# Decoder layer: gated feed-forwards, recurrent heads, convolution, cross-attention, cached states

A Trainium2 kernel in Tile, and a series of changes to it. Each change is traced through the code, then its result is given.

The activations stay in SBUF as sixteen `xs` tiles of 128 features by 320 tokens, and weights stream through `fetch` into high and low halves that `mm3` multiplies with three matmuls. Four phases run in turn: a feed-forward, a mixer of eight recurrent heads and eight convolution groups, a cross-attention, and a second feed-forward, each with its own SBUF pool beside the `const` and `main` pools. Long matmul strips call `tick`, which pumps generators in `queues` so that their short steps are traced between the matmuls of the strips. PSUM is eight banks, four under `acc` for the long matmuls and four under `sm` for the generators and other short ones. The scheduler orders accesses to each tile in code order and gives a slot at the first write from the slots of that tag that are free.

## The inputs

The reference program's inputs, by name, type and shape:

~~~text
x_prompt: float32 [1, 256, 2048]
x_sample: float32 [8, 8, 2048]
mem_prompt: float32 [1, 256, 2048]
state_hgrn: float32 [1, 8, 8, 128, 128]
state_conv: float32 [1, 8, 30, 1024]
cache_mem_k: float32 [1, 8, 256, 4, 128]
cache_mem_v: float32 [1, 8, 256, 4, 128]
norm_ffn1: float32 [1, 2048]
ffn1_w_gate: float32 [1, 2048, 5632]
ffn1_w_up: float32 [1, 2048, 5632]
ffn1_w_down: float32 [1, 5632, 2048]
norm_mix: float32 [1, 2048]
w_in: float32 [1, 2048, 6144]
hgrn_lb: float32 [2, 1024]
hgrn_gnorm: float32 [1, 128]
conv_w: float32 [1, 31, 1024]
conv_b: float32 [1, 1024]
conv_ln_g: float32 [1, 1024]
conv_ln_b: float32 [1, 1024]
w_out: float32 [1, 2048, 2048]
norm_xattn: float32 [1, 2048]
norm_mem: float32 [1, 2048]
xattn_wq: float32 [1, 2048, 512]
xattn_wk: float32 [1, 2048, 512]
xattn_wv: float32 [1, 2048, 512]
xattn_wo: float32 [1, 512, 2048]
norm_ffn2: float32 [1, 2048]
ffn2_w_gate: float32 [1, 2048, 5632]
ffn2_w_up: float32 [1, 2048, 5632]
ffn2_w_down: float32 [1, 5632, 2048]
norm_final: float32 [2048]
~~~

## The kernel

This version passes the check below.

~~~python
import dataclasses
import numpy as np
import concourse.bacc as bacc
import concourse.bass as bass
import concourse.tile as tile
from concourse import bass_utils, mybir
F32 = mybir.dt.float32
F32R = mybir.dt.float32r
U8 = mybir.dt.uint8
AF = mybir.ActivationFunctionType
ALU = mybir.AluOpType
AX = mybir.AxisListType
P = 128
DM = 2048
KT = DM // P
FF = 5632
FT = FF // P
NP = 256
NS = 64
T = NP + NS
NSEQ = 8
TS = 8
NH = 8
NC = 8
TAPS = 31
PAD = TAPS - 1
USEQ = PAD + TS
UW = PAD + NP + NSEQ * USEQ
XH = 4
MEM = 256
EPS = 1e-6
PARTS = [8, 8, 8, 8, 8, 4]
LEVELS = [(0, T), (1, T), (2, T), (4, T), (8, NP), (16, NP), (32, NP)]
V_NORM = {"ffn1": 0, "mix": 16, "xattn": 32, "mem": 48, "ffn2": 64, "final": 80}
V_LB = 96
V_GN = 112
V_CB = 113
V_LG = 121
V_LBIAS = 129
V_CW = 137
V_TOT = V_CW + TAPS * NC
G_TOT = 2 * 3 * FT + 8 + 48 + 16 + 4 + 4
def mixer_order():
    order = [("c", 0), ("c", 1)]
    for h in range(NH):
        order.append(("h", h))
        if h + 2 < NC:
            order.append(("c", h + 2))
    return order
def restride(ap, offset, dims):
    base = ap.ap
    return dataclasses.replace(ap, offset=ap.offset + offset, ap=[list(base[0])] + [list(d) for d in dims])
def hymba(tc, A, O):
    nc = tc.nc
    count = [0]
    def tl(pool, shape, dt, tag, bufs):
        count[0] += 1
        return pool.tile(shape, dt, tag=tag, name=f"{tag}_{count[0]}", bufs=bufs)
    def after(ins, first):
        tc.add_manual_dep(
            ins.ins,
            first.ins.name,
            mybir.DependencyInfo(mybir.DependencyClass.NoSync, mybir.DependencyReason.DATA),
            reason="accumulation",
        )
    with (
        tc.tile_pool(name="const", bufs=1) as cp,
        tc.tile_pool(name="main", bufs=1) as mp,
        tc.tile_pool(name="psum", bufs=1, space=bass.MemoryType.PSUM) as pp,
    ):
        def phase(name):
            return tc.tile_pool(name=name, bufs=1, reuse_waits="tile")
        def acc():
            return tl(pp, [P, 512], F32, "acc", 4)
        def sm():
            return tl(pp, [P, 512], F32, "sm", 4)
        vec = cp.tile([P, V_TOT], F32, name="vec")
        xs = [cp.tile([P, T], F32, name=f"x{k}") for k in range(KT)]
        ones = cp.tile([P, P], F32, name="ones")
        ident = cp.tile([P, P], F32, name="ident")
        eps = cp.tile([P, 1], F32, name="eps")
        msk = cp.tile([P, len(LEVELS), T], U8, name="msk")
        vmask = cp.tile([P, NSEQ], F32, name="vmask")
        at = [cp.tile([P, T], F32, name=f"at{i}") for i in range(2)]
        lb = cp.tile([P, NH], F32, name="lb")
        oml = cp.tile([P, NH], F32, name="oml")
        noml = cp.tile([P, NH], F32, name="noml")
        kT = cp.tile([P, XH, MEM], F32, name="kT")
        vM = cp.tile([P, 2, 512], F32, name="vM")
        def norm(name, k):
            c = V_NORM[name] + k
            return vec[:, c : c + 1]
        def split(hi, lo, src):
            nc.scalar.copy(hi, src)
            nc.vector.tensor_tensor(lo, src, hi.bitcast(F32), ALU.subtract)
        def pair(tag, w=T):
            return (tl(mp, [P, w], F32R, tag + "h", 16), tl(mp, [P, w], F32R, tag + "l", 16))
        fetched = [0]
        units = []
        upos = [0]
        def fetch():
            with tc.high_priority():
                raw = tl(mp, [P, 1024], F32, "raw", 3)
                g, u = divmod(fetched[0], 2)
                nc.sync.dma_start(raw, A["w"][g, :, u * 1024 : (u + 1) * 1024])
                hi = tl(mp, [P, 1024], F32R, "whi", 4)
                lo = tl(mp, [P, 1024], F32R, "wlo", 4)
                split(hi, lo, raw)
                units.append((hi, lo))
            fetched[0] += 1
        def unit():
            while fetched[0] < 2 * G_TOT and fetched[0] < upos[0] + 4:
                fetch()
            u = units[upos[0]]
            units[upos[0]] = None
            upos[0] += 1
            return u
        queues = []
        def pump():
            for q in queues:
                for _ in range(q["rate"]):
                    while q["jobs"]:
                        try:
                            next(q["jobs"][0])
                            break
                        except StopIteration:
                            q["jobs"].pop(0)
        def drain():
            while any(q["jobs"] for q in queues):
                pump()
            queues.clear()
        mms = [0]
        pace = [4]
        def tick(n):
            mms[0] += n
            if mms[0] >= pace[0]:
                mms[0] -= pace[0]
                pump()
        def mm3(out, w, kk, xh, xl, first, last):
            hi = w[0][:, kk * P : (kk + 1) * P]
            lo = w[1][:, kk * P : (kk + 1) * P]
            nc.tensor.matmul(out, hi, xh, start=first, stop=False)
            nc.tensor.matmul(out, hi, xl, start=False, stop=False)
            nc.tensor.matmul(out, lo, xh, start=False, stop=last)
            tick(1)
        def strip(xg, ps):
            for half in range(2):
                w = unit()
                for kk in range(8):
                    k = half * 8 + kk
                    mm3(ps, w, kk, *xg[k], k == 0, k == KT - 1)
        def root(r, ps, n):
            nc.scalar.activation(r, ps, AF.Ln, bias=eps, scale=1.0 / n)
            nc.scalar.activation(r, r, AF.Exp, scale=-0.5)
        class Stat:
            def __init__(self):
                self.total = tl(mp, [P, T], F32, "ssq", 1)
                self.n = 0
            def add(self, x):
                if self.n == 0:
                    nc.scalar.activation(self.total, x, AF.Square)
                else:
                    s = tl(mp, [P, T], F32, "sq", 2)
                    nc.scalar.activation(s, x, AF.Square)
                    if self.n < KT - 1:
                        nc.gpsimd.tensor_tensor(self.total, self.total, s, ALU.add)
                    else:
                        self.last = s
                self.n += 1
            def rstd(self):
                ps = sm()
                nc.tensor.matmul(ps[:, :T], ones, self.total, start=True, stop=False)
                nc.tensor.matmul(ps[:, :T], ones, self.last, start=False, stop=True)
                r = tl(mp, [P, T], F32, "r", 1)
                root(r, ps[:, :T], DM)
                return r
        def scaled_split(k, name):
            h, l = pair("xg")
            nc.scalar.activation(h, xs[k], AF.Copy, scale=norm(name, k))
            nc.vector.scalar_tensor_tensor(l, xs[k], norm(name, k), h.bitcast(F32), ALU.mult, ALU.subtract)
            return h, l
        def ffn(pool, xg, r, done):
            for pi, np_ in enumerate(PARTS):
                last_part = pi == len(PARTS) - 1
                hs = []
                for _ in range(np_):
                    pg = acc()
                    strip(xg, pg[:, :T])
                    t = tl(pool, [P, T], F32, "fa", 2)
                    nc.vector.tensor_tensor(t, pg[:, :T], r, ALU.mult)
                    nc.scalar.activation(t, t, AF.Silu)
                    nc.vector.tensor_tensor(t, t, r, ALU.mult)
                    pu = acc()
                    strip(xg, pu[:, :T])
                    hp = pair("h")
                    h = tl(pool, [P, T], F32, "fb", 2)
                    nc.vector.tensor_tensor(h, pu[:, :T], t, ALU.mult)
                    split(*hp, h)
                    hs.append(hp)
                w = None
                for n in range(KT):
                    if n * np_ % 8 == 0:
                        w = unit()
                    ps = acc()
                    for kk in range(np_):
                        mm3(ps[:, :T], w, n * np_ % 8 + kk, *hs[kk], kk == 0, kk == np_ - 1)
                    nc.vector.scalar_tensor_tensor(xs[n], ps[:, :T], 0.5, xs[n], ALU.mult, ALU.add)
                    if last_part:
                        done(n)
        nc.sync.dma_start(vec, A["vec"])
        for k in range(4):
            nc.sync.dma_start(xs[k], A["x"][k])
        fetch()
        for k in range(4, KT):
            nc.sync.dma_start(xs[k], A["x"][k])
        nc.gpsimd.memset(ones, 1.0)
        nc.gpsimd.memset(eps, EPS)
        with phase("ffn1") as fp:
            xg = [scaled_split(k, "ffn1") for k in range(KT)]
            stat = Stat()
            for k in range(KT):
                stat.add(xs[k])
            r = stat.rstd()
            nc.sync.dma_start(ident, A["ident"])
            nc.sync.dma_start(vmask, A["vmask"])
            for i0 in range(0, len(LEVELS), 3):
                i1 = min(i0 + 3, len(LEVELS))
                t = tl(fp, [P, 3, T], F32, "t4k", 2)
                nc.sync.dma_start(t[:, : i1 - i0], A["msk"][:, i0:i1, :])
                nc.vector.tensor_copy(msk[:, i0:i1, :], t[:, : i1 - i0])
            nc.gpsimd.memset(at[0], 0.0)
            nc.gpsimd.memset(at[1], 0.0)
            l0 = vec[:, V_LB : V_LB + NH]
            l1 = vec[:, V_LB + NH : V_LB + 2 * NH]
            lmax = cp.tile([P, NH], F32, name="lmax")
            le0 = cp.tile([P, NH], F32, name="le0")
            le1 = cp.tile([P, NH], F32, name="le1")
            nc.vector.tensor_tensor(lmax, l0, l1, ALU.max)
            nc.vector.tensor_tensor(le0, l0, lmax, ALU.subtract)
            nc.vector.tensor_tensor(le1, l1, lmax, ALU.subtract)
            nc.scalar.activation(le0, le0, AF.Exp)
            nc.scalar.activation(le1, le1, AF.Exp)
            nc.vector.tensor_tensor(le1, le0, le1, ALU.add)
            nc.vector.reciprocal(le1, le1)
            nc.vector.tensor_tensor(lb, le0, le1, ALU.mult)
            nc.vector.tensor_scalar(oml, lb, -1.0, 1.0, ALU.mult, ALU.add)
            nc.vector.tensor_scalar(noml, lb, 1.0, None, ALU.subtract)
            mtot = tl(fp, [P, 1024], F32, "mtot", 1)
            for g in range(4):
                m = tl(fp, [P, 1024], F32, "t4k", 2)
                nc.sync.dma_start(m, A["mem"][:, g, :])
                if g == 0:
                    nc.scalar.activation(mtot, m, AF.Square)
                else:
                    nc.scalar.activation(m, m, AF.Square)
                    nc.gpsimd.tensor_tensor(mtot, mtot, m, ALU.add)
            nc.gpsimd.tensor_tensor(mtot[:, :512], mtot[:, :512], mtot[:, 512:], ALU.add)
            nc.gpsimd.tensor_tensor(mtot[:, :MEM], mtot[:, :MEM], mtot[:, MEM:512], ALU.add)
            ps = sm()
            nc.tensor.matmul(ps[:, :MEM], ones, mtot[:, :MEM], start=True, stop=True)
            rmem = cp.tile([P, MEM], F32, name="rmem")
            root(rmem, ps[:, :MEM], DM)
            stat1 = Stat()
            ffn(fp, xg, r, lambda n: stat1.add(xs[n]))
        with phase("mixer") as wk:
            def tmp(tag, bufs=2, w=T):
                return tl(wk, [P, w], F32, tag, bufs)
            def mem_proj():
                pv = [acc() for _ in range(2)]
                for k in range(KT):
                    if k % 4 == 0:
                        m = tl(wk, [P, 4, MEM], F32, "t4", 4)
                        nc.sync.dma_start(m.rearrange("p a b -> p (a b)"), A["mem"][:, k // 4, :])
                    mx = m[:, k % 4, :]
                    nc.vector.scalar_tensor_tensor(mx, mx, norm("mem", k), rmem, ALU.mult, ALU.mult)
                    mh, ml = pair("h", MEM)
                    split(mh, ml, mx)
                    if k % 2 == 0:
                        w = unit()
                    b = slice(k % 2 * 512, k % 2 * 512 + 512)
                    for mt in range(2):
                        a = slice(mt * P, (mt + 1) * P)
                        nc.tensor.matmul(pv[mt], mh[:, a], w[0][:, b], start=k == 0, stop=False)
                        nc.tensor.matmul(pv[mt], mh[:, a], w[1][:, b], start=False, stop=False)
                        nc.tensor.matmul(pv[mt], ml[:, a], w[0][:, b], start=False, stop=k == KT - 1)
                        tick(2)
                return pv
            r = stat1.rstd()
            pv = mem_proj()
            for mt in range(2):
                nc.scalar.copy(vM[:, mt, :], pv[mt])
            nc.sync.dma_start(O["mv"], vM)
            xg = []
            for k in range(KT):
                t = tmp("gt")
                nc.vector.scalar_tensor_tensor(t, xs[k], norm("mix", k), r, ALU.mult, ALU.mult)
                hp = pair("xg")
                split(*hp, t)
                xg.append(hp)
            dws = [None] * NC
            csum = []
            oc = [None] * KT
            def conv_in(c):
                u = tl(wk, [P, UW], F32, "u", 2)
                nc.gpsimd.memset(u[:, :PAD], 0.0)
                nc.sync.dma_start(u[:, PAD + NP :], A["conv"][c])
                pa, pb = acc(), acc()
                strip(xg, pa[:, :T])
                strip(xg, pb[:, :T])
                us = u[:, PAD + NP :].rearrange("p (s j) -> p s j", j=USEQ)
                sg = tmp("sg", 2)
                nc.scalar.activation(sg, pb[:, :T], AF.Sigmoid)
                nc.vector.tensor_tensor(u[:, PAD : PAD + NP], pa[:, :NP], sg[:, :NP], ALU.mult)
                nc.vector.tensor_tensor(
                    us[:, :, PAD:],
                    pa[:, NP:T].rearrange("p (s j) -> p s j", j=TS),
                    sg[:, NP:].rearrange("p (s j) -> p s j", j=TS),
                    ALU.mult,
                )
                nc.sync.dma_start(O["conv"][c], u[:, NP:])
                return u, us
            def conv_taps(c, u, us):
                dw = tl(wk, [P, T], F32, "dw", NC)
                ds = dw[:, NP:].rearrange("p (s j) -> p s j", j=TS)
                cb = vec[:, V_CB + c : V_CB + c + 1]
                for j in range(TAPS):
                    cw = vec[:, V_CW + j * NC + c : V_CW + j * NC + c + 1]
                    if j == 0:
                        nc.vector.tensor_scalar(dw[:, :NP], u[:, :NP], cw, cb, ALU.mult, ALU.add)
                        nc.vector.tensor_scalar(ds, us[:, :, :TS], cw, cb, ALU.mult, ALU.add)
                    else:
                        nc.vector.scalar_tensor_tensor(dw[:, :NP], u[:, j : j + NP], cw, dw[:, :NP], ALU.mult, ALU.add)
                        nc.vector.scalar_tensor_tensor(ds, us[:, :, j : j + TS], cw, ds, ALU.mult, ALU.add)
                    yield
                dws[c] = dw
                if c == 0:
                    csum.append(tmp("csum", 1))
                    nc.gpsimd.tensor_copy(csum[0], dw)
                else:
                    nc.gpsimd.tensor_tensor(csum[0], csum[0], dw, ALU.add)
            def conv_norm():
                ps = sm()
                nc.tensor.matmul(ps[:, :T], ones, csum[0], start=True, stop=True)
                mu = tmp("mu", 1)
                nc.scalar.mul(mu, ps[:, :T], 1.0 / (NC * P))
                vs = tmp("csum", 1)
                yield
                for c in range(NC):
                    nc.vector.tensor_tensor(dws[c], dws[c], mu, ALU.subtract)
                    if c == 0:
                        nc.scalar.activation(vs, dws[c], AF.Square)
                    else:
                        s = tl(mp, [P, T], F32, "sq", 2)
                        nc.scalar.activation(s, dws[c], AF.Square)
                        nc.gpsimd.tensor_tensor(vs, vs, s, ALU.add)
                    yield
                ps = sm()
                nc.tensor.matmul(ps[:, :T], ones, vs, start=True, stop=True)
                rs = tmp("mu", 1)
                root(rs, ps[:, :T], NC * P)
                yield
                for c in range(NC):
                    nc.vector.tensor_tensor(dws[c], dws[c], rs, ALU.mult)
                    nc.scalar.activation(
                        dws[c],
                        dws[c],
                        AF.Silu,
                        bias=vec[:, V_LBIAS + c : V_LBIAS + c + 1],
                        scale=vec[:, V_LG + c : V_LG + c + 1],
                    )
                    oc[NH + c] = pair("h")
                    split(*oc[NH + c], dws[c])
                    yield
            def head_in(h):
                s0 = tl(wk, [P, NSEQ, P], F32, "t4", 4)
                nc.sync.dma_start(s0, A["s0"][h])
                pf = acc()
                strip(xg, pf[:, :T])
                f = tmp("f")
                nc.scalar.activation(f, pf[:, :T], AF.Sigmoid)
                qk = tl(wk, [P, 2 * T], F32, "qk", 2)
                q, k = qk[:, :T], qk[:, T:]
                nc.gpsimd.tensor_scalar(k, f, noml[:, h : h + 1], oml[:, h : h + 1], ALU.mult, ALU.add)
                nc.gpsimd.tensor_scalar(f, f, oml[:, h : h + 1], lb[:, h : h + 1], ALU.mult, ALU.add)
                pq = acc()
                strip(xg, pq[:, :T])
                sg = tmp("sg", 2)
                nc.scalar.activation(sg, pq[:, :T], AF.Sigmoid)
                nc.vector.tensor_tensor(q, pq[:, :T], sg, ALU.mult)
                pi = acc()
                strip(xg, pi[:, :T])
                vT = tmp("vT")
                nc.scalar.copy(vT, pi[:, :T])
                pg = acc()
                strip(xg, pg[:, :T])
                gt = tmp("gt")
                nc.scalar.activation(gt, pg[:, :T], AF.Sigmoid)
                nc.vector.scalar_tensor_tensor(gt, pg[:, :T], vec[:, V_GN : V_GN + 1], gt, ALU.mult, ALU.mult)
                return s0, f, qk, vT, gt
            def to_tokens(src, tag, bufs):
                ps = sm()
                for b, t0 in enumerate((0, P, T - P)):
                    nc.tensor.transpose(ps[:, b * P : (b + 1) * P], src[:, t0 : t0 + P], ident)
                out = tl(wk, [P, 3, P], F32, tag, bufs)
                nc.scalar.copy(out.rearrange("p a b -> p (a b)"), ps[:, : 3 * P])
                return out
            def head(h, s0, f, qk, vT, gt):
                q, k = qk[:, :T], qk[:, T:]
                a = at[h % 2]
                fall = tmp("fall", 2)
                fp = f
                foff = 0
                vt = None
                for i, (H, w) in enumerate(LEVELS):
                    g = sm()
                    for b in range(2):
                        s = slice(b * P, (b + 1) * P)
                        nc.tensor.matmul(g[:, s], k[:, s], q[:, s], start=True, stop=True)
                    if w == T:
                        nc.tensor.matmul(g[:, NP:T], k[:, T - P :], q[:, NP:], start=True, stop=True)
                    if H == 0:
                        nc.vector.tensor_tensor(q, q, f, ALU.mult)
                    else:
                        nb = w // (2 * H)
                        dst = restride(qk, H, [[T - H, 2], [2 * H, nb], [1, H]])
                        mul = restride(fp, 0, [[1, 2], [2, nb], [0, H]])
                        nc.vector.tensor_tensor(dst, dst, mul, ALU.mult)
                        nf = fall[:, foff : foff + nb]
                        nc.vector.tensor_tensor(nf, restride(fp, 0, [[2, nb]]), restride(fp, 1, [[2, nb]]), ALU.mult)
                        if H == 4:
                            f8 = foff + NP // 8
                        fp = nf
                        foff += nb
                    nc.vector.copy_predicated(a[:, :w], msk[:, i, :w], g[:, :w])
                    if i == 1:
                        vt = to_tokens(vT, "vt", 2)
                    yield
                f64 = foff - NP // 64
                ket = to_tokens(k, "ket", 1)
                up = slice(64, P)
                vm = tl(wk, [P, NSEQ, P], F32, "t4", 4)
                nc.gpsimd.tensor_tensor(
                    vm[up],
                    vt[up, 2:3, :].to_broadcast([64, NSEQ, P]),
                    vmask[up].unsqueeze(2).to_broadcast([64, NSEQ, P]),
                    ALU.mult,
                )
                yield
                po = sm()
                first = nc.tensor.matmul(po[:, :P], vt[:, 0, :], a[:, :P], start=True, stop=False, skip_group_check=True)
                def more(*args):
                    after(nc.tensor.matmul(*args, start=False, stop=True, skip_group_check=True), first)
                more(po[:, P:NP], vt[:, 1, :], a[:, P:NP])
                more(po[:, NP:T], vt[:, 2, :], a[:, NP:])
                for i in range(NSEQ):
                    s = slice(NP + i * TS, NP + (i + 1) * TS)
                    more(po[:, s], s0[:, i, :], q[:, s])
                yield
                nc.gpsimd.tensor_tensor(
                    s0, s0, fall[:, f8 : f8 + NSEQ].unsqueeze(2).to_broadcast([P, NSEQ, P]), ALU.mult
                )
                pu = [sm(), sm()]
                st = tl(wk, [P, 4, P], F32, "st", 1)
                for c in range(4):
                    rows = slice((c % 2) * 64, (c % 2) * 64 + 64)
                    cs = slice(c // 2 * P, (c // 2 + 1) * P)
                    nc.tensor.matmul(pu[c % 2][:, cs], ket[rows, c // 2, :], vt[rows, c // 2, :], start=True, stop=True)
                yield
                for c in range(4):
                    cs = slice(c // 2 * P, (c // 2 + 1) * P)
                    if c == 0:
                        nc.vector.tensor_copy(st[:, 0, :], pu[0][:, cs])
                    else:
                        nc.vector.scalar_tensor_tensor(
                            st[:, c, :], st[:, c - 1, :], fall[:, f64 + c : f64 + c + 1], pu[c % 2][:, cs], ALU.mult, ALU.add
                        )
                nc.sync.dma_start(O["sp"][h], st[:, 3, :])
                yield
                for c in range(3):
                    s = slice((c + 1) * 64, (c + 2) * 64)
                    more(po[:, s], st[:, c, :], q[:, s])
                yield
                o2 = tmp("vT")
                nc.scalar.activation(o2, po[:, :T], AF.Square)
                yield
                for b in range(2):
                    ps = sm()
                    nc.tensor.matmul(
                        ps,
                        ket[up, 2, :],
                        vm[up, 4 * b : 4 * b + 4, :].rearrange("p a b -> p (a b)"),
                        start=True,
                        stop=True,
                    )
                    so = s0[:, 4 * b : 4 * b + 4, :].rearrange("p a b -> p (a b)")
                    nc.vector.tensor_tensor(so, so, ps, ALU.add)
                nc.sync.dma_start(O["ss"][h], s0)
                ps = sm()
                nc.tensor.matmul(ps[:, :T], ones, o2, start=True, stop=True)
                root(o2, ps[:, :T], P)
                yield
                nc.vector.tensor_tensor(o2, po[:, :T], o2, ALU.mult)
                nc.vector.tensor_tensor(o2, o2, gt, ALU.mult)
                oc[h] = pair("h")
                split(*oc[h], o2)
            hq = {"rate": 1, "jobs": []}
            cq = {"rate": 2, "jobs": []}
            queues.extend([hq, cq])
            for kind, i in mixer_order():
                if kind == "c":
                    cq["jobs"].append(conv_taps(i, *conv_in(i)))
                    if i == NC - 1:
                        cq["jobs"].append(conv_norm())
                else:
                    hq["jobs"].append(head(i, *head_in(i)))
            pv = mem_proj()
            drain()
            kM = tl(wk, [P, 2, 512], F32, "t4", 4)
            for mt in range(2):
                nc.scalar.copy(kM[:, mt, :], pv[mt])
            nc.sync.dma_start(O["mk"], kM)
            for h in range(XH):
                ps = sm()
                for mt in range(2):
                    s = slice(mt * P, (mt + 1) * P)
                    nc.tensor.transpose(ps[:, s], kM[:, mt, h * P : (h + 1) * P], ident)
                nc.scalar.copy(kT[:, h, :], ps[:, :MEM])
            stat = Stat()
            xn = []
            for n in range(KT):
                ps = acc()
                for half in range(2):
                    w = unit()
                    for kk in range(8):
                        src = oc[kk + (0 if half else NH)]
                        mm3(ps[:, :T], w, kk, *src, half == 0 and kk == 0, half == 1 and kk == 7)
                nc.vector.tensor_tensor(xs[n], ps[:, :T], xs[n], ALU.add)
                xn.append(scaled_split(n, "xattn"))
                stat.add(xs[n])
            xg = xn
        with phase("xattn") as ap:
            scale = float(128.0**-0.5)
            r = stat.rstd()
            qs = []
            qms = []
            os_ = []
            pm = ap.tile([P, 1024], F32, name="pm")
            nc.gpsimd.memset(pm, 0.0)
            for h in range(XH):
                qm = ap.tile([P, NSEQ, 32], F32, name=f"qm{h}")
                nc.gpsimd.memset(qm, 0.0)
                qms.append(qm)
            kv = {}
            def load_kv(name, j):
                for g in range(4):
                    t = tl(ap, [P, 1024], F32, "kv", 8)
                    nc.sync.dma_start(t, A[name][j, g])
                    kv[name, j, g] = t
            def exps(ps, out, n, sums):
                mx = tl(ap, [P, n], F32, f"mx{n}", 2)
                nc.vector.tensor_reduce(mx, ps, AX.X, ALU.max)
                nc.vector.tensor_scalar(mx, mx, -scale, None, ALU.mult)
                for j in range(n):
                    nc.scalar.activation(
                        out[:, j, :], ps[:, j, :], AF.Exp, bias=mx[:, j : j + 1], scale=scale, accum_out=sums[:, j : j + 1]
                    )
                nc.vector.reciprocal(sums, sums)
            def qstrip(h):
                ps = acc()
                strip(xg, ps[:, :T])
                q = tl(ap, [P, T], F32, "q", XH)
                nc.vector.tensor_tensor(q, ps[:, :T], r, ALU.mult)
                nc.gpsimd.tensor_copy(
                    restride(qms[h].rearrange("p a b -> p (a b)"), 0, [[128, 2], [40, 4], [1, TS]]),
                    restride(q, NP, [[32, 2], [TS, 4], [1, TS]]),
                )
                qs.append(q)
                os_.append(pair("h"))
            def attend(h):
                ps = sm()
                for j in range(2):
                    nc.tensor.matmul(
                        ps[:, j * 256 : (j + 1) * 256], qs[h][:, j * P : (j + 1) * P], kT[:, h, :], start=True, stop=True
                    )
                pr = tl(ap, [P, 2, MEM], F32, "pr", 2)
                sums = tl(ap, [P, 2], F32, "sums", 2)
                exps(ps.rearrange("p (a b) -> p a b", a=2), pr, 2, sums)
                for j in range(2):
                    nc.vector.tensor_scalar(pr[:, j, :], pr[:, j, :], sums[:, j : j + 1], None, ALU.mult)
                yield
                yield
                pt = sm()
                for mc in range(2):
                    for j in range(2):
                        nc.tensor.transpose(
                            pt[:, mc * 256 + j * P : mc * 256 + (j + 1) * P], pr[:, j, mc * P : (mc + 1) * P], ident
                        )
                pT = tl(ap, [P, 2, NP], F32, "pT", 2)
                nc.scalar.copy(pT.rearrange("p a b -> p (a b)"), pt)
                yield
                po = sm()
                for mc in range(2):
                    nc.tensor.matmul(
                        po[:, :NP], vM[:, mc, h * P : (h + 1) * P], pT[:, mc, :], start=mc == 0, stop=mc == 1
                    )
                split(os_[h][0][:, :NP], os_[h][1][:, :NP], po[:, :NP])
            def attend_sample(j):
                ps = sm()
                for i4 in range(4):
                    for c in range(4):
                        h, i = 2 * j + c // 2, (c % 2) * 4 + i4
                        nc.tensor.matmul(
                            ps[c * 32 : (c + 1) * 32, :MEM],
                            qms[h][:, i, :],
                            kv["ck", j, i // 2][:, ((i % 2) * 2 + c // 2) * MEM : ((i % 2) * 2 + c // 2 + 1) * MEM],
                            start=i4 == 0,
                            stop=i4 == 3,
                            tile_position=(0, c * 32),
                        )
                    yield
                pr = tl(ap, [P, 1, MEM], F32, "prs", 2)
                sums = tl(ap, [P, 1], F32, "sums1", 2)
                exps(ps[:, :MEM].unsqueeze(1), pr, 1, sums)
                yield
                yield
                pt = sm()
                for mc in range(2):
                    nc.tensor.transpose(pt[:, mc * P : (mc + 1) * P], pr[:, 0, mc * P : (mc + 1) * P], ident)
                nc.vector.tensor_copy(
                    restride(pm, 0, [[P, 8], [40, 4], [1, TS]]), pt[:, :256].rearrange("p (a b c) -> p a b c", a=8, b=4)
                )
                yield
                po = sm()
                for mc in range(2):
                    for i4 in range(4):
                        for c in range(4):
                            i = (c % 2) * 4 + i4
                            b = mc * 512 + c * 128 + i4 * 32
                            v0 = (i % 2) * 512 + mc * 256 + (c // 2) * P
                            nc.tensor.matmul(
                                po[c * 32 : (c + 1) * 32, :P],
                                pm[:, b : b + 32],
                                kv["cv", j, i // 2][:, v0 : v0 + P],
                                start=mc == 0 and i4 == 0,
                                stop=mc == 1 and i4 == 3,
                                tile_position=(0, c * 32),
                            )
                        yield
                on = tl(ap, [P, P], F32, "on", 2)
                nc.vector.tensor_scalar(on, po[:, :P], sums, None, ALU.mult)
                yield
                pt = sm()
                nc.tensor.transpose(pt[:, :P], on, ident)
                for c in range(2):
                    h = 2 * j + c
                    split(os_[h][0][:, NP:], os_[h][1][:, NP:], pt[:, c * 64 : (c + 1) * 64])
            aq = {"rate": 1, "jobs": []}
            sq = {"rate": 1, "jobs": []}
            queues.extend([aq, sq])
            pace[0] = 2
            load_kv("ck", 0)
            load_kv("cv", 0)
            load_kv("ck", 1)
            load_kv("cv", 1)
            for h in range(XH):
                qstrip(h)
                aq["jobs"].append(attend(h))
                if h % 2:
                    sq["jobs"].append(attend_sample(h // 2))
            drain()
            stat = Stat()
            xg = []
            for n in range(KT):
                if n % 2 == 0:
                    w = unit()
                ps = acc()
                for kk in range(XH):
                    mm3(ps[:, :T], w, n % 2 * 4 + kk, *os_[kk], kk == 0, kk == XH - 1)
                nc.vector.tensor_tensor(xs[n], ps[:, :T], xs[n], ALU.add)
                xg.append(scaled_split(n, "ffn2"))
                stat.add(xs[n])
        with phase("ffn2") as fp:
            r = stat.rstd()
            stat1 = Stat()
            def last(n):
                stat1.add(xs[n])
                nc.scalar.activation(xs[n], xs[n], AF.Copy, scale=norm("final", n))
            ffn(fp, xg, r, last)
            r = stat1.rstd()
            for k in range(KT):
                eng = nc.gpsimd if k % 3 == 2 else nc.vector
                eng.tensor_tensor(xs[k], xs[k], r, ALU.mult)
                nc.sync.dma_start(O["y"][k], xs[k])
def strips(w):
    k, n = w.shape
    a = w.reshape(k // P, P, n // P, P).transpose(2, 1, 0, 3)
    return a.reshape(n // P, P, k)
def downs(w):
    out = []
    f0 = 0
    for np_ in PARTS:
        a = w[f0 * P : (f0 + np_) * P].reshape(np_, P, KT, P).transpose(2, 1, 0, 3)
        g = 16 // np_
        a = a.reshape(KT // g, g, P, np_ * P).transpose(0, 2, 1, 3)
        out.append(a.reshape(KT // g, P, 2048))
        f0 += np_
    return out
def ffn_groups(w_gate, w_up, w_down):
    g, u, d = strips(w_gate), strips(w_up), downs(w_down)
    out = []
    f0 = 0
    for pi, np_ in enumerate(PARTS):
        for j in range(f0, f0 + np_):
            out += [g[j : j + 1], u[j : j + 1]]
        out.append(d[pi])
        f0 += np_
    return out
def pack(i):
    f = {k: np.asarray(v) for k, v in i.items()}
    groups = ffn_groups(f["ffn1_w_gate"][0], f["ffn1_w_up"][0], f["ffn1_w_down"][0])
    def rows(w):
        return w.reshape(4, 4, P, 512).transpose(0, 2, 1, 3).reshape(4, P, 2048)
    groups.append(rows(f["xattn_wv"][0]))
    win = strips(f["w_in"][0])
    for kind, j in mixer_order():
        cols = (32 + j, 40 + j) if kind == "c" else (8 + j, j, 16 + j, 24 + j)
        groups += [win[c : c + 1] for c in cols]
    groups.append(rows(f["xattn_wk"][0]))
    wout = strips(f["w_out"][0])
    groups.append(np.concatenate([wout[:, :, 1024:], wout[:, :, :1024]], axis=2))
    groups.append(strips(f["xattn_wq"][0]))
    wo = strips(f["xattn_wo"][0])
    groups.append(wo.reshape(4, 4, P, 512).transpose(0, 2, 1, 3).reshape(4, P, 2048))
    groups += ffn_groups(f["ffn2_w_gate"][0], f["ffn2_w_up"][0], f["ffn2_w_down"][0])
    w = np.concatenate(groups, axis=0)
    x = np.concatenate([f["x_prompt"][0], f["x_sample"].reshape(NS, DM)], axis=0)
    x = np.ascontiguousarray(x.T).reshape(KT, P, T)
    mem = np.ascontiguousarray(f["mem_prompt"][0].T.reshape(KT, P, MEM).transpose(1, 0, 2)).reshape(P, 4, 1024)
    def cols(v):
        return v.reshape(-1, P).T
    vec = np.concatenate(
        [cols(f[n]) for n in ("norm_ffn1", "norm_mix", "norm_xattn", "norm_mem", "norm_ffn2", "norm_final")]
        + [cols(f[n]) for n in ("hgrn_lb", "hgrn_gnorm", "conv_b", "conv_ln_g", "conv_ln_b")]
        + [cols(f["conv_w"])],
        axis=1,
    )
    s0 = np.ascontiguousarray(f["state_hgrn"][0].transpose(1, 2, 0, 3))
    buf = np.zeros((NC, P, NSEQ, USEQ), np.float32)
    buf[:, :, :, :PAD] = f["state_conv"][0].reshape(NSEQ, PAD, NC, P).transpose(2, 3, 0, 1)
    ck = f["cache_mem_k"][0].reshape(4, 2, MEM, 2, 2, P).transpose(3, 0, 5, 1, 4, 2)
    cv = f["cache_mem_v"][0].reshape(4, 2, 2, P, 2, 2, P).transpose(4, 0, 3, 1, 2, 5, 6)
    msk = np.zeros((P, len(LEVELS), T), np.float32)
    rows = np.arange(P)[:, None]
    for t0 in (0, P, NP):
        n = min(P, T - t0)
        base = t0 if t0 < NP else T - P
        s = base + rows
        t = t0 + np.arange(n)[None, :]
        for j, (H, wd) in enumerate(LEVELS):
            if t0 >= wd:
                continue
            if H == 0:
                m = s == t
            else:
                m = (s // (2 * H) == t // (2 * H)) & (s % (2 * H) < H) & (t % (2 * H) >= H)
            msk[:, j, t0 : t0 + n] = m
    vmask = np.zeros((P, NSEQ), np.float32)
    for j in range(NSEQ):
        vmask[64 + j * TS : 64 + (j + 1) * TS, j] = 1.0
    return {
        "w": w,
        "x": x,
        "mem": mem,
        "vec": np.ascontiguousarray(vec),
        "s0": s0,
        "conv": buf.reshape(NC, P, NSEQ * USEQ),
        "ck": np.ascontiguousarray(ck).reshape(2, 4, P, 1024),
        "cv": np.ascontiguousarray(cv).reshape(2, 4, P, 1024),
        "ident": np.eye(P, dtype=np.float32),
        "msk": msk,
        "vmask": vmask,
    }
OUTS = {
    "y": (KT, P, T),
    "sp": (NH, P, P),
    "ss": (NH, P, NSEQ, P),
    "conv": (NC, P, PAD + NSEQ * USEQ),
    "mk": (P, 2, XH * P),
    "mv": (P, 2, XH * P),
}
def kernel(**inputs):
    arrays = {"in_" + k: v for k, v in pack(inputs).items()}
    nc = bacc.Bacc("TRN2", target_bir_lowering=False, num_devices=1, dynamic_dma_scratch_size=1024)
    A = {
        k[3:]: nc.dram_tensor(k, v.shape, mybir.dt.from_np(v.dtype), kind="ExternalInput").ap()
        for k, v in arrays.items()
    }
    O = {k: nc.dram_tensor("out_" + k, s, F32, kind="ExternalOutput").ap() for k, s in OUTS.items()}
    with tile.TileContext(nc) as tc:
        hymba(tc, A, O)
    res = bass_utils.run_bass_kernel_spmd(nc, [arrays], core_ids=[0]).results[0]
    got = {k: np.asarray(res["out_" + k]) for k in OUTS}
    y = got["y"].reshape(DM, T).T
    conv = got["conv"]
    cs = conv[:, :, PAD:].reshape(NC, P, NSEQ, USEQ)[:, :, :, TS:]
    return (
        np.ascontiguousarray(y[:NP]).reshape(1, NP, DM),
        np.ascontiguousarray(y[NP:]).reshape(NSEQ, TS, DM),
        got["sp"].reshape(1, 1, NH, P, P),
        np.ascontiguousarray(conv[:, :, :PAD].transpose(2, 0, 1)).reshape(1, 1, PAD, NC * P),
        np.ascontiguousarray(got["mk"].transpose(1, 0, 2)).reshape(1, 1, MEM, XH, P),
        np.ascontiguousarray(got["mv"].transpose(1, 0, 2)).reshape(1, 1, MEM, XH, P),
        np.ascontiguousarray(got["ss"].transpose(2, 0, 1, 3)).reshape(1, NSEQ, NH, P, P),
        np.ascontiguousarray(cs.transpose(2, 3, 0, 1)).reshape(1, NSEQ, PAD, NC * P),
    )
~~~

## The check

Each version is built for the chip and then run in the instruction-level simulator with its race detector on. The run must end, and the outputs must be finite and agree with the reference within bounds. A version can fail by a data race (a PSUM bank conflict among them), a semaphore race, a deadlock, NaN or inf, wrong values, a read of memory that it has not written, or a refusal by the build. The simulator fills memory that was never written with NaN and refuses most reads of bytes that still belong to an earlier tile. Tile gives a tile its slot at its first write; tiles of one tag take their slots in the order in which the code first writes them, while other ready work may be reordered; a deadlock over slots is found when the kernel is built.

## Change 1, to the kernel above

~~~diff
--- before.py
+++ after.py
@@ -125,16 +125,15 @@
                             break
                         except StopIteration:
                             q["jobs"].pop(0)
-        def drain():
-            while any(q["jobs"] for q in queues):
-                pump()
-            queues.clear()
+        def drain(q):
+            for j in q["jobs"]:
+                for _ in j:
+                    pass
+            q["jobs"] = []
         mms = [0]
-        pace = [4]
-        def tick(n):
-            mms[0] += n
-            if mms[0] >= pace[0]:
-                mms[0] -= pace[0]
+        def tick(every):
+            mms[0] += 1
+            if mms[0] % every == 0:
                 pump()
         def mm3(out, w, kk, xh, xl, first, last):
             hi = w[0][:, kk * P : (kk + 1) * P]
@@ -142,7 +141,7 @@
             nc.tensor.matmul(out, hi, xh, start=first, stop=False)
             nc.tensor.matmul(out, hi, xl, start=False, stop=False)
             nc.tensor.matmul(out, lo, xh, start=False, stop=last)
-            tick(1)
+            tick(4)
         def strip(xg, ps):
             for half in range(2):
                 w = unit()
@@ -514,7 +513,9 @@
                 else:
                     hq["jobs"].append(head(i, *head_in(i)))
             pv = mem_proj()
-            drain()
+            drain(cq)
+            drain(hq)
+            queues.clear()
             kM = tl(wk, [P, 2, 512], F32, "t4", 4)
             for mt in range(2):
                 nc.scalar.copy(kM[:, mt, :], pv[mt])
@@ -655,19 +656,29 @@
                     h = 2 * j + c
                     split(os_[h][0][:, NP:], os_[h][1][:, NP:], pt[:, c * 64 : (c + 1) * 64])
             aq = {"rate": 1, "jobs": []}
-            sq = {"rate": 1, "jobs": []}
-            queues.extend([aq, sq])
-            pace[0] = 2
+            queues.append(aq)
             load_kv("ck", 0)
             load_kv("cv", 0)
             load_kv("ck", 1)
             load_kv("cv", 1)
-            for h in range(XH):
-                qstrip(h)
-                aq["jobs"].append(attend(h))
-                if h % 2:
-                    sq["jobs"].append(attend_sample(h // 2))
-            drain()
+            qstrip(0)
+            aq["jobs"].append(attend(0))
+            qstrip(1)
+            aq["jobs"].append(attend_sample(0))
+            aq["jobs"].append(attend(1))
+            qstrip(2)
+            aq["jobs"].append(attend(2))
+            qstrip(3)
+            a3, s3 = attend(3), attend_sample(1)
+            live = [s3, a3, *aq["jobs"]]
+            aq["jobs"] = []
+            queues.clear()
+            while live:
+                for g in list(live):
+                    try:
+                        next(g)
+                    except StopIteration:
+                        live.remove(g)
             stat = Stat()
             xg = []
             for n in range(KT):
~~~

The change makes `tick` count calls modulo its argument, drains `cq` before `hq`, and puts the attention jobs in one queue whose remainder is interleaved from `live`. Two things are to be checked: whether every matmul of `attend_sample(0)` that reads `pm` is issued before `attend_sample(1)` rewrites it, and whether the interleaved jobs never need more `sm` slots than four.

`mm3` now calls `tick(4)`, so a `strip` of 16 `mm3` pumps four times; 3200 `tick` calls come before `qstrip(0)`, a multiple of four. `attend(0)` takes its four `next` calls in `qstrip(1)`. `attend_sample(0)` gets calls 1 to 4 in `qstrip(2)` and 5 to 8 in `qstrip(3)`. Its call 7 writes `pm`, and calls 8 to 15 issue the `po` matmuls that read it.

`live` starts with `attend_sample(1)`, so round seven opens with that job's call 7, the `nc.vector.tensor_copy` into `pm`. `attend_sample(0)` has had 8 + 6 = 14 calls by then. Its call 15, `mc` 1 and `i4` 3, comes later in code order and multiplies heads 2 and 3's probabilities into the rows of heads 0 and 1.

In `sm`, `po` of the first sample job and `ps` of the second hold two slots. `attend(2)`, third in line for two `pr` and two `pT` buffers, can hold a third while `attend(3)` uses the fourth to free one. Four suffice, so the run ends, with samples 3 and 7 wrong.

Verdict: it gives wrong values.

Result: the version gave wrong values.

~~~text
output 0 (1, 256, 2048): relative error 7.441e-06 (under 2e-2 is asked for); farthest at (0, 182, 1970): -3.926877737045288 for -3.926936388015747
output 1 (8, 8, 2048): relative error 2.066e-01 (under 2e-2 is asked for); farthest at (3, 6, 1941): -0.723115086555481 for 1.4355577230453491
output 2 (1, 1, 8, 128, 128): relative error 1.396e-06 (under 2e-2 is asked for); farthest at (0, 0, 7, 81, 80): 1.5223721265792847 for 1.5223650932312012
output 3 (1, 1, 30, 1024): relative error 5.950e-07 (under 2e-2 is asked for); farthest at (0, 0, 20, 561): -1.9980080127716064 for -1.9980107545852661
output 4 (1, 1, 256, 4, 128): relative error 4.485e-07 (under 2e-2 is asked for); farthest at (0, 0, 13, 0, 15): -1.3647745847702026 for -1.3647773265838623
[cut]
~~~

## Change 2, to the kernel above

~~~diff
--- before.py
+++ after.py
@@ -142,7 +142,7 @@
             nc.tensor.matmul(out, hi, xh, start=first, stop=False)
             nc.tensor.matmul(out, hi, xl, start=False, stop=False)
             nc.tensor.matmul(out, lo, xh, start=False, stop=last)
-            tick(1)
+            tick(4)
         def strip(xg, ps):
             for half in range(2):
                 w = unit()
@@ -544,8 +544,11 @@
             qs = []
             qms = []
             os_ = []
-            pm = ap.tile([P, 1024], F32, name="pm")
-            nc.gpsimd.memset(pm, 0.0)
+            pms = []
+            for j in range(2):
+                pm = ap.tile([P, 16, 64], F32, name=f"pm{j}")
+                nc.gpsimd.memset(pm, 0.0)
+                pms.append(pm)
             for h in range(XH):
                 qm = ap.tile([P, NSEQ, 32], F32, name=f"qm{h}")
                 nc.gpsimd.memset(qm, 0.0)
@@ -553,7 +556,7 @@
             kv = {}
             def load_kv(name, j):
                 for g in range(4):
-                    t = tl(ap, [P, 1024], F32, "kv", 8)
+                    t = tl(ap, [P, 1024], F32, "kv", 9)
                     nc.sync.dma_start(t, A[name][j, g])
                     kv[name, j, g] = t
             def exps(ps, out, n, sums):
@@ -626,6 +629,7 @@
                 pt = sm()
                 for mc in range(2):
                     nc.tensor.transpose(pt[:, mc * P : (mc + 1) * P], pr[:, 0, mc * P : (mc + 1) * P], ident)
+                pm = pms[j].rearrange("p a b -> p (a b)")
                 nc.vector.tensor_copy(
                     restride(pm, 0, [[P, 8], [40, 4], [1, TS]]), pt[:, :256].rearrange("p (a b c) -> p a b c", a=8, b=4)
                 )
~~~

The change has `mm3` call `tick(4)`, gives each `attend_sample` its own zeroed tile in `pms`, and raises `kv` to nine buffers. Two things are to be checked: whether the `xattn` pool still fits in SBUF with the added tiles, and whether at the new pump rate the mixer's jobs can always obtain slots of their tags, `h` and `sm` included.

The `xattn` pool now holds, per partition, two `pm` tiles of 4 KiB (8), four `qm` of 1 KiB (4), nine `kv` of 4 KiB (36), four `q` of 1.25 KiB (5), `pr` 4, `pT` 4, `prs` 2 and `on` 1. That is 64 KiB before `mx` and `sums`.

Two pools stay open around it. `main` has 64 tiles of 1280 bytes for the `xg` and `h` pairs (80), `raw` 12, `whi` 16, `wlo` 16 and 5 for `ssq`, `sq` and `r`: 129 KiB. `const` has 20 KiB of `xs`, 8 of `kT` and `vM`, and with `vec`, `msk`, `at` and the rest exceeds 36 KiB. The Trainium skill's SBUF page gives 224 KiB per partition, so less than 59 KiB remains for 64.

In the mixer a head holds at most `po` and two `pu` from one call to the next, and `conv_norm` takes one `ps`: four `sm` slots. Only the last `h` pair of the second `mem_proj` finds sixteen `oc` pairs held, and the output projection that frees them does not need it. The pool alone stops the build.

Verdict: the build refuses it.

Result: the version was refused by the build.

~~~text
ValueError: Not enough space for pool "xattn" with 64.25 kb per partition, max_allocated=0 in MemoryType.SB. There was 57.375 kb per partition left
  Pool allocated at kernel.py:541
  line 804, in kernel: hymba(tc, A, O)
  line 67, in hymba: tc.tile_pool(name="const", bufs=1) as cp,
~~~

## Change 3, to the kernel above

~~~diff
--- before.py
+++ after.py
@@ -125,16 +125,15 @@
                             break
                         except StopIteration:
                             q["jobs"].pop(0)
-        def drain():
-            while any(q["jobs"] for q in queues):
-                pump()
-            queues.clear()
+        def drain(q):
+            for j in q["jobs"]:
+                for _ in j:
+                    pass
+            q["jobs"] = []
         mms = [0]
-        pace = [4]
-        def tick(n):
-            mms[0] += n
-            if mms[0] >= pace[0]:
-                mms[0] -= pace[0]
+        def tick(every):
+            mms[0] += 1
+            if mms[0] % every == 0:
                 pump()
         def mm3(out, w, kk, xh, xl, first, last):
             hi = w[0][:, kk * P : (kk + 1) * P]
@@ -142,7 +141,7 @@
             nc.tensor.matmul(out, hi, xh, start=first, stop=False)
             nc.tensor.matmul(out, hi, xl, start=False, stop=False)
             nc.tensor.matmul(out, lo, xh, start=False, stop=last)
-            tick(1)
+            tick(4)
         def strip(xg, ps):
             for half in range(2):
                 w = unit()
@@ -459,20 +458,20 @@
                 nc.gpsimd.tensor_tensor(
                     s0, s0, fall[:, f8 : f8 + NSEQ].unsqueeze(2).to_broadcast([P, NSEQ, P]), ALU.mult
                 )
-                pu = [sm(), sm()]
+                pu = sm()
                 st = tl(wk, [P, 4, P], F32, "st", 1)
                 for c in range(4):
                     rows = slice((c % 2) * 64, (c % 2) * 64 + 64)
-                    cs = slice(c // 2 * P, (c // 2 + 1) * P)
-                    nc.tensor.matmul(pu[c % 2][:, cs], ket[rows, c // 2, :], vt[rows, c // 2, :], start=True, stop=True)
+                    cs = slice(c * P, (c + 1) * P)
+                    nc.tensor.matmul(pu[:, cs], ket[rows, c // 2, :], vt[rows, c // 2, :], start=True, stop=True)
                 yield
                 for c in range(4):
-                    cs = slice(c // 2 * P, (c // 2 + 1) * P)
+                    cs = slice(c * P, (c + 1) * P)
                     if c == 0:
-                        nc.vector.tensor_copy(st[:, 0, :], pu[0][:, cs])
+                        nc.vector.tensor_copy(st[:, 0, :], pu[:, cs])
                     else:
                         nc.vector.scalar_tensor_tensor(
-                            st[:, c, :], st[:, c - 1, :], fall[:, f64 + c : f64 + c + 1], pu[c % 2][:, cs], ALU.mult, ALU.add
+                            st[:, c, :], st[:, c - 1, :], fall[:, f64 + c : f64 + c + 1], pu[:, cs], ALU.mult, ALU.add
                         )
                 nc.sync.dma_start(O["sp"][h], st[:, 3, :])
                 yield
@@ -514,7 +513,9 @@
                 else:
                     hq["jobs"].append(head(i, *head_in(i)))
             pv = mem_proj()
-            drain()
+            drain(cq)
+            drain(hq)
+            queues.clear()
             kM = tl(wk, [P, 2, 512], F32, "t4", 4)
             for mt in range(2):
                 nc.scalar.copy(kM[:, mt, :], pv[mt])
@@ -655,19 +656,29 @@
                     h = 2 * j + c
                     split(os_[h][0][:, NP:], os_[h][1][:, NP:], pt[:, c * 64 : (c + 1) * 64])
             aq = {"rate": 1, "jobs": []}
-            sq = {"rate": 1, "jobs": []}
-            queues.extend([aq, sq])
-            pace[0] = 2
+            queues.append(aq)
             load_kv("ck", 0)
             load_kv("cv", 0)
             load_kv("ck", 1)
             load_kv("cv", 1)
-            for h in range(XH):
-                qstrip(h)
-                aq["jobs"].append(attend(h))
-                if h % 2:
-                    sq["jobs"].append(attend_sample(h // 2))
-            drain()
+            qstrip(0)
+            aq["jobs"].append(attend(0))
+            qstrip(1)
+            aq["jobs"].append(attend_sample(0))
+            aq["jobs"].append(attend(1))
+            qstrip(2)
+            aq["jobs"].append(attend(2))
+            qstrip(3)
+            a3, s3 = attend(3), attend_sample(1)
+            live = [s3, a3, *aq["jobs"]]
+            aq["jobs"] = []
+            queues.clear()
+            while live:
+                for g in list(live):
+                    try:
+                        next(g)
+                    except StopIteration:
+                        live.remove(g)
             stat = Stat()
             xg = []
             for n in range(KT):
~~~

The change puts the four state products of `head` in one `pu` tile, redefines `tick` and `drain`, and interleaves the remaining attention jobs from `live`. Two things are to be checked: whether the `pu` matmuls on different `rows` may share one PSUM bank, and whether `pm` keeps the values of `attend_sample(0)` until its last `po` matmul is issued.

`pu = sm()` is one tile of 512 fp32 columns, 2 KiB, which is one PSUM bank. For `c` 0 the operands are `ket` and `vt` at partitions 0 to 63, for `c` 1 at 64 to 127. Each product has 64 contraction rows and 128 output partitions, so the two are different row tiles of the array, and both write all four quadrants of that bank. They are issued one after the other on TensorE, and no wait stands between them.

The Trainium skill's PSUM page says that different row tiles cannot access one bank at the same time, that software must order them, and that such writes raise a collision at four or more columns. Here each writes 128. Disjoint `cs` columns do not help, because the bank is what collides: a race.

For `pm`, four pumps per `strip` leave `attend_sample(0)` at call 8 when `live` starts. `attend_sample(1)` rewrites `pm` in round seven, ahead of call 15, which still reads it. That is a second fault, but `head` runs in the mixer, before `xattn`, so the bank race is met first.

Verdict: it fails with a data race.

Result: the version failed with a data race.

~~~text
PsumBankConflict: PSUM bank conflict (core 0): PE WRITE(sm_1454_10216) and the earlier PE WRITE(sm_1454_10216) both use PSUM bank 0, partitions 0-31, and nothing orders them: the earlier instruction is PE instruction #6977 and engine PE is only synchronized with PE instructions through #6941. PSUM collision: two Tensor Engine matmuls from different row tiles (stationary operands at SBUF partitions 0 and 64, tiling mode 64x128) write the same PSUM bank quadrant (partitions 0-127 and 0-127) without ordering. The PE array runs different row tiles of one tiling mode concurrently; on trn2 this is NRT error 1004 (PSUM_COLLISION) at 4 or more fp32 columns per matmul and silently wrong sums at 1-2 columns. Order the two with a semaphore wait, or put them on different banks. (neuron-cc's scheduler fences such pairs, in a pass concourse does not run; Tile serializes the accesses to each PSUM bank.)
[cut]
~~~

## Change 4, to the kernel above

~~~diff
--- before.py
+++ after.py
@@ -662,12 +662,24 @@
             load_kv("cv", 0)
             load_kv("ck", 1)
             load_kv("cv", 1)
-            for h in range(XH):
-                qstrip(h)
-                aq["jobs"].append(attend(h))
-                if h % 2:
-                    sq["jobs"].append(attend_sample(h // 2))
-            drain()
+            qstrip(0)
+            aq["jobs"].append(attend(0))
+            qstrip(1)
+            aq["jobs"].append(attend_sample(0))
+            aq["jobs"].append(attend(1))
+            qstrip(2)
+            aq["jobs"].append(attend(2))
+            qstrip(3)
+            a3, s3 = attend(3), attend_sample(1)
+            live = [s3, a3, *aq["jobs"]]
+            aq["jobs"] = []
+            queues.clear()
+            while live:
+                for g in list(live):
+                    try:
+                        next(g)
+                    except StopIteration:
+                        live.remove(g)
             stat = Stat()
             xg = []
             for n in range(KT):
~~~

The change queues `attend_sample(0)` in `aq` between `attend(0)` and `attend(1)`, and replaces `drain` in this phase with a round-robin over `live`. Two things are to be checked: whether `attend_sample(0)` has issued its last read of `pm` before `attend_sample(1)` overwrites it, and whether the generators in `live` can all get `sm` slots in the order of their first writes.

`pace[0] = 2` and `tick(1)` still hold here, so a `strip` of 16 `mm3` pumps eight times. `attend(0)` uses four of them in `qstrip(1)`. `attend_sample(0)`, next in `aq`, gets calls 1 to 8 in `qstrip(2)` and 9 to 16 in `qstrip(3)`. Call 7 writes `pm`, calls 8 to 15 read it, and call 16 scales `po` into `on`. Only then is `live` built, and `attend_sample(1)` writes `pm` in its round seven. All eight groups of reads stand before that write in code order, so the tracked dependency holds the write behind them.

In `live`, the `ps` of `attend_sample(1)` keeps one `sm` slot through rounds one to five. `attend(3)`, `attend(1)` and `attend(2)` share two `pr` buffers, so the third keeps its score tile until the transposes of `attend(3)` in round three free one; those take a third slot. `pT` repeats this in round four, again with three. The final `pt` of `attend_sample(0)` is read out in the call that writes it. Each of these waits needs three of the four slots, so every first write gets one in order.

Verdict: it passes the check.

Result: the version passed the check.

## Change 5, on top of change 4

~~~diff
--- before.py
+++ after.py
@@ -125,16 +125,15 @@
                             break
                         except StopIteration:
                             q["jobs"].pop(0)
-        def drain():
-            while any(q["jobs"] for q in queues):
-                pump()
-            queues.clear()
+        def drain(q):
+            for j in q["jobs"]:
+                for _ in j:
+                    pass
+            q["jobs"] = []
         mms = [0]
-        pace = [4]
-        def tick(n):
-            mms[0] += n
-            if mms[0] >= pace[0]:
-                mms[0] -= pace[0]
+        def tick(every):
+            mms[0] += 1
+            if mms[0] % every == 0:
                 pump()
         def mm3(out, w, kk, xh, xl, first, last):
             hi = w[0][:, kk * P : (kk + 1) * P]
@@ -142,7 +141,7 @@
             nc.tensor.matmul(out, hi, xh, start=first, stop=False)
             nc.tensor.matmul(out, hi, xl, start=False, stop=False)
             nc.tensor.matmul(out, lo, xh, start=False, stop=last)
-            tick(1)
+            tick(4)
         def strip(xg, ps):
             for half in range(2):
                 w = unit()
@@ -459,20 +458,20 @@
                 nc.gpsimd.tensor_tensor(
                     s0, s0, fall[:, f8 : f8 + NSEQ].unsqueeze(2).to_broadcast([P, NSEQ, P]), ALU.mult
                 )
-                pu = [sm(), sm()]
+                pu = sm()
                 st = tl(wk, [P, 4, P], F32, "st", 1)
                 for c in range(4):
                     rows = slice((c % 2) * 64, (c % 2) * 64 + 64)
-                    cs = slice(c // 2 * P, (c // 2 + 1) * P)
-                    nc.tensor.matmul(pu[c % 2][:, cs], ket[rows, c // 2, :], vt[rows, c // 2, :], start=True, stop=True)
+                    cs = slice(c * P, (c + 1) * P)
+                    nc.tensor.matmul(pu[:, cs], ket[rows, c // 2, :], vt[rows, c // 2, :], start=True, stop=True)
                 yield
                 for c in range(4):
-                    cs = slice(c // 2 * P, (c // 2 + 1) * P)
+                    cs = slice(c * P, (c + 1) * P)
                     if c == 0:
-                        nc.vector.tensor_copy(st[:, 0, :], pu[0][:, cs])
+                        nc.vector.tensor_copy(st[:, 0, :], pu[:, cs])
                     else:
                         nc.vector.scalar_tensor_tensor(
-                            st[:, c, :], st[:, c - 1, :], fall[:, f64 + c : f64 + c + 1], pu[c % 2][:, cs], ALU.mult, ALU.add
+                            st[:, c, :], st[:, c - 1, :], fall[:, f64 + c : f64 + c + 1], pu[:, cs], ALU.mult, ALU.add
                         )
                 nc.sync.dma_start(O["sp"][h], st[:, 3, :])
                 yield
@@ -514,7 +513,9 @@
                 else:
                     hq["jobs"].append(head(i, *head_in(i)))
             pv = mem_proj()
-            drain()
+            drain(cq)
+            drain(hq)
+            queues.clear()
             kM = tl(wk, [P, 2, 512], F32, "t4", 4)
             for mt in range(2):
                 nc.scalar.copy(kM[:, mt, :], pv[mt])
@@ -544,8 +545,11 @@
             qs = []
             qms = []
             os_ = []
-            pm = ap.tile([P, 1024], F32, name="pm")
-            nc.gpsimd.memset(pm, 0.0)
+            pms = []
+            for j in range(2):
+                pm = ap.tile([P, 16, 64], F32, name=f"pm{j}")
+                nc.gpsimd.memset(pm, 0.0)
+                pms.append(pm)
             for h in range(XH):
                 qm = ap.tile([P, NSEQ, 32], F32, name=f"qm{h}")
                 nc.gpsimd.memset(qm, 0.0)
@@ -553,7 +557,7 @@
             kv = {}
             def load_kv(name, j):
                 for g in range(4):
-                    t = tl(ap, [P, 1024], F32, "kv", 8)
+                    t = tl(ap, [P, 1024], F32, "kv", 9)
                     nc.sync.dma_start(t, A[name][j, g])
                     kv[name, j, g] = t
             def exps(ps, out, n, sums):
@@ -626,6 +630,7 @@
                 pt = sm()
                 for mc in range(2):
                     nc.tensor.transpose(pt[:, mc * P : (mc + 1) * P], pr[:, 0, mc * P : (mc + 1) * P], ident)
+                pm = pms[j].rearrange("p a b -> p (a b)")
                 nc.vector.tensor_copy(
                     restride(pm, 0, [[P, 8], [40, 4], [1, TS]]), pt[:, :256].rearrange("p (a b c) -> p a b c", a=8, b=4)
                 )
@@ -655,9 +660,7 @@
                     h = 2 * j + c
                     split(os_[h][0][:, NP:], os_[h][1][:, NP:], pt[:, c * 64 : (c + 1) * 64])
             aq = {"rate": 1, "jobs": []}
-            sq = {"rate": 1, "jobs": []}
-            queues.extend([aq, sq])
-            pace[0] = 2
+            queues.append(aq)
             load_kv("ck", 0)
             load_kv("cv", 0)
             load_kv("ck", 1)
~~~

The change redefines `tick` and `drain`, holds the state products of `head` in one `pu` tile, gives each `attend_sample` its own `pms` tile, and adds a `kv` buffer. Two things are to be checked: whether each `pms` tile serves only its own `attend_sample` under the interleaving of `live`, and whether the four `pu` matmuls can share one bank without disturbing each other.

`attend_sample(j)` takes `pm = pms[j].rearrange("p a b -> p (a b)")`, so the copy of job 1 goes to `pms[1]` and the `po` matmuls of job 0 read `pms[0]`, whatever the order in `live`. Each tile has its own `memset`. This place holds.

The `pu` matmuls for `c` 0 and 1 use partitions 0 to 63 and 64 to 127, two row tiles, and write the same bank with no wait between them. The Trainium skill's PSUM page names that as a collision. It is a fault, but one that only a run can meet.

The build comes first. Per partition `xattn` asks for `pms` 8 KiB, `qm` 4, nine `kv` 36, `q` 5, `pr` 4, `pT` 4, `prs` 2 and `on` 1: 64 KiB and the small statistics. The open `main` pool takes 129 KiB (80 of pairs, 44 of weight buffers, 5 of statistics) and `const` over 36. SBUF has 224 KiB per partition, so less than 59 KiB is left. The pool cannot be placed, and no instruction runs.

Verdict: the build refuses it.

Result: the version was refused by the build.

~~~text
ValueError: Not enough space for pool "xattn" with 64.25 kb per partition, max_allocated=0 in MemoryType.SB. There was 57.375 kb per partition left
  Pool allocated at kernel.py:542
  line 815, in kernel: hymba(tc, A, O)
  line 67, in hymba: tc.tile_pool(name="const", bufs=1) as cp,
~~~

## Change 6, on top of change 4

~~~diff
--- before.py
+++ after.py
@@ -125,16 +125,15 @@
                             break
                         except StopIteration:
                             q["jobs"].pop(0)
-        def drain():
-            while any(q["jobs"] for q in queues):
-                pump()
-            queues.clear()
+        def drain(q):
+            for j in q["jobs"]:
+                for _ in j:
+                    pass
+            q["jobs"] = []
         mms = [0]
-        pace = [4]
-        def tick(n):
-            mms[0] += n
-            if mms[0] >= pace[0]:
-                mms[0] -= pace[0]
+        def tick(every):
+            mms[0] += 1
+            if mms[0] % every == 0:
                 pump()
         def mm3(out, w, kk, xh, xl, first, last):
             hi = w[0][:, kk * P : (kk + 1) * P]
@@ -514,7 +513,9 @@
                 else:
                     hq["jobs"].append(head(i, *head_in(i)))
             pv = mem_proj()
-            drain()
+            drain(cq)
+            drain(hq)
+            queues.clear()
             kM = tl(wk, [P, 2, 512], F32, "t4", 4)
             for mt in range(2):
                 nc.scalar.copy(kM[:, mt, :], pv[mt])
@@ -655,9 +656,7 @@
                     h = 2 * j + c
                     split(os_[h][0][:, NP:], os_[h][1][:, NP:], pt[:, c * 64 : (c + 1) * 64])
             aq = {"rate": 1, "jobs": []}
-            sq = {"rate": 1, "jobs": []}
-            queues.extend([aq, sq])
-            pace[0] = 2
+            queues.append(aq)
             load_kv("ck", 0)
             load_kv("cv", 0)
             load_kv("ck", 1)
~~~

The change makes `tick` pump on every multiple of its argument, leaves `mm3` at `tick(1)`, drains `cq` before `hq`, and drops `sq` and `pace`. Two things are to be checked: whether `attend_sample(0)` is past its `pm` reads when `attend_sample(1)` writes `pm`, and whether the second `mem_proj` can get its `h` slots while the `oc` pairs are held.

`tick(1)` pumps on every `mm3`, so a `strip` gives 16 pumps. `attend(0)` ends in `qstrip(1)`. `attend_sample(0)` takes calls 1 to 16 in `qstrip(2)`, and calls 8 to 15 are its reads of `pm`. The first pump of `qstrip(3)` ends it, before `attend_sample(1)` even exists. The write of `pm` follows every read.

A `head_in` gives 64 pumps; a head needs 15 calls, `conv_taps(7)` with `conv_norm` fewer than 128. So seven heads and all eight convolution groups have written `oc` before the second `mem_proj`: 15 of 16 `h` pairs. `mem_proj` pumps once per `k`, and its pairs for `k` 0 to 14 use the last slot in turn. The fifteenth pump, at the end of `k` 14, gives that slot to `oc[7]`.

The pair of `k` 15 then waits for the output projection to finish reading `oc`. That work needs nothing from `k` 15: `pv` holds two `acc` banks and leaves two, and the last `mem_proj` weights hold one of four `whi` slots. It runs first and frees the pair.

Verdict: it passes the check.

Result: the version passed the check.
